# A change to a kernel

A Trainium2 kernel in Tile. Each change is traced through the code before it is run; then its result is given, and at the end why.

## The inputs

From the reference program:

~~~python
D_MODEL = 1024
BATCH = 1
SEQ = 2048
DEPTH = 1
DEC_BATCH = 8
DEC_SEQ = 4
PAST_LEN = 16384
PAGE_SIZE = 128
N_META = 16
D_MIX = D_MODEL
LRU_WIDTH = D_MIX // 2
LRU_HEADS = 8
LRU_HEAD_DIM = LRU_WIDTH // LRU_HEADS
LRU_C = 8.0
CONV_K = 4
SSD_INNER = D_MIX - LRU_WIDTH
SSD_HEAD_DIM = 64
SSD_HEADS = SSD_INNER // SSD_HEAD_DIM
SSD_GROUPS = 2
SSD_STATE = 128
SSD_CONV_DIM = SSD_INNER + 2 * SSD_GROUPS * SSD_STATE
SSD_CHUNK = 128
D_FF = 3 * D_MODEL
FFN_CONV_K = 3
P_IN = 2 * LRU_WIDTH + SSD_INNER + SSD_CONV_DIM + SSD_HEADS
EPS = 1e-6
kernel_name = "hymba_rglru_ssd_convffn_step"
_first_inputs = setup_inputs
_narrow_inputs = setup_inputs
~~~

The reference program's inputs, by name, type and shape:

~~~text
x_prompt: float32 [1, 2048, 1024]
x_sample: float32 [8, 4, 1024]
state_lru_conv: float32 [1, 8, 3, 512]
state_lru_h: float32 [1, 8, 512]
state_ssd_conv: float32 [1, 8, 3, 1024]
state_ssd: float32 [1, 8, 8, 64, 128]
state_ffn_conv: float32 [1, 8, 2, 6144]
meta_tokens: float32 [16, 1024]
norm_mix: float32 [1, 1024]
w_in: float32 [1, 1024, 2568]
lru_conv_w: float32 [1, 4, 512]
lru_conv_b: float32 [1, 512]
lru_wa: float32 [1, 8, 64, 64]
lru_ba: float32 [1, 512]
lru_wx: float32 [1, 8, 64, 64]
lru_bx: float32 [1, 512]
lru_a_param: float32 [1, 512]
lru_out_norm: float32 [1, 512]
ssd_conv_w: float32 [1, 4, 1024]
ssd_conv_b: float32 [1, 1024]
ssd_dt_bias: float32 [1, 8]
ssd_a_log: float32 [1, 8]
ssd_d: float32 [1, 8]
ssd_out_norm: float32 [1, 512]
w_out: float32 [1, 1024, 1024]
norm_ffn: float32 [1, 1024]
ffn_w_up: float32 [1, 1024, 6144]
ffn_conv_w: float32 [1, 3, 6144]
ffn_conv_b: float32 [1, 6144]
ffn_w_down: float32 [1, 3072, 1024]
norm_final: float32 [1024]
~~~

## The kernel

This version passes the check below. Parts that the changes do not touch are left out, as marked.

~~~python
import contextlib
import itertools
import math
import concourse.bass as bass
import concourse.tile as tile
from concourse import mybir
F32 = mybir.dt.float32
F32R = mybir.dt.float32r
BF16 = mybir.dt.bfloat16
AF = mybir.ActivationFunctionType
ALU = mybir.AluOpType
MUL, ADD, SUB, MAX = ALU.mult, ALU.add, ALU.subtract, ALU.max
PSUM = bass.MemoryType.PSUM
DRAM = bass.MemoryType.DRAM
P = 128
D = 1024
NS, NSS, NM = 8, 4, 16
SROWS = NS * NSS
MISC = SROWS + NM
NT = 16
EPS = 1e-6
GC1 = 0.044715
GC0 = math.sqrt(2.0 / math.pi)
PLAN_A = [["m", 0, 1], [2, 3, 4], [5, 6, 7], [8, 9, 10], [11, 12, 13], [14, 15]]
PLAN_B = [["m", 0, 1, 2, 3], [4, 5, 6, 7], [8, 9, 10, 11], [12, 13, 14, 15]]
NMAX = 384
SMALL = [("lcw", (4, 4)), ("lcb", (4,)), ("scw", (8, 4)), ("scb", (8,)), ("ba", (4,)), ("bx", (4,)), ("apar", (4,)), ("lon", (4,)), ("son", (4,)), ("dvec", (4,)), ("dtb", (8,)), ("alog", (8,)), ("st_lh", (4, 8)), ("st_lc", (4, 8, 3)), ("st_sc", (8, 8, 3)), ("w_dt", (8, 8)), ("U", (128,)), ("M1", (128,)), ("ones", (128,)), ("wa", (4, 128)), ("wx", (4, 128))]
SMALL_W = sum(math.prod(z) for _, z in SMALL)
NFMAX = 546
AHEAD = 2
START = len(PLAN_A[0])
START2 = 3 * START + 1
GT_BUFS = 2
LOADS_B1, LOADS_B, SPLITS_B = 4, 3, 3
SLOTS = {
    "first": {
        2: "dt_turn R0", 7: "seg0 decays R1", 9: "chunk20", 10: "gates0 misc0", 11: "gates1 misc1",
        12: "gates2 misc2 chunk30", 13: "chunk40 seg1 chunk21 gates3 R2", 14: "chunk31 norm0 scan lru0",
        15: "lru1 seg2 norm1 chunk41", 16: "chunk22 lru2", 17: "chunk32 lru3", 18: "chunk42 norm2 ssd0", 19: "ssd1",
        20: "ssd2 rstd0 ssd3", 22: "turn0", 23: "rstd1 turn1", 24: "turn2", 28: "turn3", 29: "turn4", 31: "turn5",
    },
    "mid": {
        1: "dt_turn", 2: "R0", 4: "decays", 6: "seg0 R1", 10: "gates0 chunk20", 11: "gates1 chunk30 seg1",
        12: "chunk40 R2 gates2", 13: "gates3 scan chunk21", 14: "chunk31 lru0", 15: "seg2 norm0 chunk41 lru1",
        16: "chunk22 norm1 lru2", 17: "lru3 chunk32", 18: "chunk42 ssd0 rstd0 norm2", 19: "ssd1", 20: "ssd2",
        21: "ssd3", 23: "rstd1 turn0", 25: "turn1 turn2", 27: "turn3", 29: "turn4", 31: "turn5",
    },
    "mid2": {
        1: "dt_turn", 2: "R0", 5: "decays", 6: "seg0 R1", 10: "chunk20 gates0", 11: "gates1 chunk30 seg1",
        12: "gates2 chunk40 R2", 13: "gates3 chunk21 scan", 14: "chunk31 lru0", 15: "seg2 lru1 chunk41 norm0",
        16: "chunk22 norm1 lru2", 17: "chunk32 lru3", 18: "chunk42 ssd0", 19: "ssd1", 20: "ssd2 rstd0", 21: "turn0",
        22: "ssd3", 23: "rstd1 turn1", 26: "turn2", 29: "turn3",
    },
    "last": {
        0: "dt_turn", 2: "R0", 5: "decays", 6: "seg0 R1", 9: "chunk20", 10: "gates0 chunk30 seg1",
        11: "gates1 chunk40", 12: "gates2 chunk21", 13: "gates3 scan chunk31", 14: "gain lru0",
        15: "chunk41 norm0 lru1", 16: "norm1 lru2", 17: "norm2 lru3", 19: "ssd0 ssd1", 20: "rstd0 ssd2",
        21: "turn0 turn1 ssd3", 22: "turn2 rstd1", 23: "turn3 turn4 norm3", 24: "turn5 norm4 turn6", 25: "turn7",
        26: "turn8", 27: "turn9",
    },
}
class Bag:
    pass
def build(tc, i, o):
    nc = tc.nc
    V, A, G, PE = nc.vector, nc.scalar, nc.gpsimd, nc.tensor
    ld = nc.sync.dma_start
    prog = []
    with contextlib.ExitStack() as es:
        es.enter_context(tc.manual_schedule(engines={mybir.EngineType.PE}))
        cp = es.enter_context(tc.tile_pool(name="const", bufs=1))
        wp = es.enter_context(tc.tile_pool(name="w", bufs=3))
        pp = es.enter_context(tc.tile_pool(name="ps", bufs=2, space=PSUM))
        hp = es.enter_context(tc.tile_pool(name="h", bufs=1))
        dp = es.enter_context(tc.tile_pool(name="scr", bufs=1, space=DRAM))
        xr = es.enter_context(tc.tile_pool(name="xr", bufs=1, side="right"))
        side = es.enter_context(contextlib.ExitStack())
        hh = side.enter_context(tc.tile_pool(name="hh", bufs=1, side="right"))
        phase = es.enter_context(contextlib.ExitStack())
        ja = phase.enter_context(tc.tile_pool(name="ja", bufs=1))
        junks = [lambda: ja.tile([P, D], BF16, name="junk", tag="junk")]
        raws = []
        def row_tile():
            return xr.tile([P, D], F32, name="x", tag="x", bufs=3)
        ident = cp.tile([P, P], F32, name="ident", tag="ident")
        gain = cp.tile([P, D], F32, name="gain", tag="gain")
        neghalf = cp.tile([P, 1], F32, name="neghalf", tag="neghalf")
        x2d = [dp.tile([P, D], F32, name=f"x2_{t}", tag=f"x2_{t}") for t in range(NT)]
        x2m = dp.tile([SROWS + 2, D], F32, name="x2_m", tag="x2_m")
        def psum(tag):
            return pp.tile([P, 512], F32, name=tag, tag=tag)
        def divide(hi, lo, raw, E=V):
            A.activation(hi, raw, AF.Copy)
            E.tensor_tensor(lo, raw, hi.bitcast(F32), op=SUB)
        class Plain:
            def __init__(self, src, room=lambda: wp.tile([P, 1024], F32, name="wraw", tag="wraw", bufs=2)):
                self.src, self.room = src, room
            def load(self):
                self.raw = self.room()
                ld(self.raw, self.src)
            def split(self, E=V):
                hi, lo = (wp.tile([P, 1024], F32R, name=nm, tag=nm) for nm in ("whi", "wlo"))
                divide(hi, lo, self.raw, E)
                self.out = hi, lo, self.raw
        def mms(ps, pairs):
            for k, (l, r) in enumerate(pairs):
                PE.matmul(ps, l, r, start=(k == 0), stop=(k == len(pairs) - 1))
        def group_mm(ps, w, h, n0, n1):
            mms(ps[:, :n1 - n0], [(w[z][:, c * P:(c + 1) * P], h[y][:, c, n0:n1])
                                  for c in range(8) for z, y in ((0, 0), (0, 1), (1, 0))])
        def tile_mm(ps, w2, yh, yl, ks, off, T, lo_last=False):
            seq = []
            for z, (wh, wl, _) in enumerate(w2):
                y = [[h[:, ks[2 * z + j], off:off + T] for h in (yh, yl)] for j in range(2)]
                w = [[h[:, j * 512:j * 512 + 512] for h in (wh, wl)] for j in range(2)]
                prs = [((y[j][0], w[j][0]), (y[j][0], w[j][1]), (y[j][1], w[j][0])) for j in range(2)]
                if lo_last:
                    prs = [(p[0], p[2]) for p in prs] + [(p[1],) for p in prs]
                seq += [m for p in prs for m in p]
            mms(ps[:T, :], seq)
        def rstd_tile():
            return hp.tile([P, 1], F32, name="rstd", tag="rstd", bufs=4)
        def sum_squares(x, rows, width, ss=None):
            if ss is None:
                ss = hp.tile([P, 1], F32, name="nss", tag="nss", bufs=4)
            A.activation(junks[-1]()[:rows, :width], x, AF.Square, accum_out=ss[:rows])
            return ss
        def rstd_of(ss, rows, width):
            r = rstd_tile()
            G.tensor_scalar(r[:rows], ss[:rows], 1.0 / width, EPS, op0=MUL, op1=ADD)
            G.tensor_tensor(r[:rows], r[:rows], neghalf[:rows], op=ALU.pow)
            return r
        class Normed:
            def __init__(self, tiles):
                self.tiles = tiles
                self.h = None
                self.x = {}
            def alloc(self):
                if self.h is None:
                    self.h = [hh.tile([P, 8, NFMAX], F32R, name=nm, tag=nm) for nm in ("hhi", "hlo")]
            def load(self, q):
                src, off, rows = self.tiles[q]
                x = self.x[q] = row_tile()
                v, load = src()
                if load:
                    ld(x[:rows], v)
                return x if load else v
            def norm(self, q, y=None):
                rows = self.tiles[q][2]
                if y is None:
                    y = self.load(q)
                x = self.x[q]
                r = rstd_of(sum_squares(y[:rows], rows, D), rows, D)
                V.scalar_tensor_tensor(x[:rows], y[:rows], r[:rows], gain[:rows], op0=MUL, op1=MUL)
            def turn(self, q, half):
                self.alloc()
                x = self.x[q]
                _, off, rows = self.tiles[q]
                hhi, hlo = self.h
                c0 = 4 * half
                ps = psum("tr")
                for c in range(4):
                    PE.transpose(ps[:, c * rows:(c + 1) * rows], x[:rows, (c0 + c) * P:(c0 + c + 1) * P],
                                 ident[:rows, :rows])
                pv = ps[:, 0:4 * rows].rearrange("p (c t) -> p c t", c=4)
                hv = hhi[:, c0:c0 + 4, off:off + rows]
                A.activation(hv, pv, AF.Copy)
                V.tensor_tensor(hlo[:, c0:c0 + 4, off:off + rows], pv, hv.bitcast(F32), op=SUB)
        class Halves:
            def __init__(self, tiles, pairs):
                self.tiles = tiles
                self.pairs = pairs
                self.h = None
                self.x = {}
            def norm(self, q):
                rows, load = self.tiles[q]
                x = self.x[q] = k.spare_row() if q == 3 else row_tile()
                y = load(x)
                r = rstd_of(sum_squares(y[:rows], rows, D), rows, D)
                V.scalar_tensor_tensor(x[:rows], y[:rows], r[:rows], gain[:rows], op0=MUL, op1=MUL)
            def turn(self, p, stage):
                if self.h is None:
                    self.h = [k.hb.tile([P, 2, 4, 256], F32R, name=f"h{z}", tag=f"h{z}") for z in range(7)]
# ... lines 184 to 192 left out
                def hi(z):
                    return self.h[z][:, 0, :, off:off + n]
                def lo(z):
                    return self.h[z][:, 1, :, off:off + n]
                def room():
                    return raws[-1]()[:, :4 * n].rearrange("p (c t) -> p c t", c=4)
                def given(z):
                    A.activation(hi(z), pv, AF.Copy)
                    V.tensor_tensor(lo(z), pv, hi(z).bitcast(F32), op=SUB)
                def own(z, raw, E=G):
                    A.activation(hi(z), raw, AF.Copy)
                    E.tensor_tensor(lo(z), raw, hi(z).bitcast(F32), op=SUB)
                if stage == 0:
                    self.t3 = room()
                    A.activation(self.t3, pv, AF.Copy)
                elif stage == 1:
                    self.t1 = room()
                    V.tensor_tensor(self.t1, self.t3, pv, op=SUB)
                    given(B11)
                elif stage == 2:
                    self.t2 = room()
                    V.tensor_tensor(self.t2, pv, self.t1, op=SUB)
                    V.tensor_tensor(self.t3, pv, self.t3, op=SUB)
                    given(B22)
                    own(T1, self.t1)
                    own(T3, self.t3)
                else:
                    t4 = room()
                    V.tensor_tensor(t4, pv, self.t2, op=SUB)
                    given(B21)
                    own(T2, self.t2)
                    own(T4, t4, V)
        def add(fn, *srcs):
            prog.append((fn, srcs))
        def weave(main, side):
            for k, (fn, srcs) in enumerate(main):
                add(fn, *srcs)
                for task in side.get(k, ()):
                    add(task)
            assert all(k < len(main) for k in side)
        k = Bag()
        for nm, v in list(locals().items()):
            if nm != "k":
                setattr(k, nm, v)
        k.tail = lambda: None
        h_b = Normed(b_tiles(k))
        phase_a(k, h_b)
        phase_b(k, h_b)
        flat = [s if hasattr(s, "load") else Plain(s) for fn, srcs in prog for s in srcs]
        loaded, split, used = 0, 0, 0
        early = sum(len(srcs) for _, srcs in prog[:k.begin_b]) + 2
        begin = contextlib.ExitStack()
        order = {mybir.EngineType.DVE, mybir.EngineType.Activation, mybir.EngineType.Pool}
        begin.enter_context(tc.manual_schedule(engines=order))
        for n, (fn, srcs) in enumerate(prog):
            if n < START:
                fn()
                continue
            if n == START2:
                begin.close()
            bound = len(flat) if n > k.begin_b else early
            b = n > k.begin_c
            while loaded < min(bound, used + len(srcs) + (LOADS_B if b else LOADS_B1 if n > k.begin_b else AHEAD)):
                flat[loaded].load()
                loaded += 1
            while split < min(bound, used + len(srcs) + (SPLITS_B if b else AHEAD if n >= START2 else 0)):
                flat[split].split(*(() if split else (G,)))
                split += 1
            ws = [z.out for z in flat[used:used + len(srcs)]]
            used += len(srcs)
            if fn is k.tail:
                end = es.enter_context(tc.manual_schedule(engines=order))
                continue
            fn(*ws)
def b_tiles(k):
    tiles, off = [], 0
    for t in PLAN_B[0]:
        rows = SROWS + 2 if t == "m" else P
        tiles.append((lambda t=t: (k.x2m if t == "m" else k.x2d[t], True), off, rows))
        off += rows
    return tiles
def b_halves(k, si):
    tiles, pairs = [], []
    for z, q in enumerate((0, 2, 1, 3)):
        def rows(x, q=q):
            k.ld(x, k.x2d[PLAN_B[si][q]])
            return x
        tiles.append((P, rows))
        if z % 2:
            pairs.append(((z - 1, 0), (z, 0), P, z // 2 * P))
    return k.Halves(tiles, pairs)
def softplus_small(k, pool, x, n):
    V, A = k.V, k.A
    def t(nm):
        return pool.tile([P, n], F32, name=nm, tag="sp_" + nm + str(n), bufs=1)
    ax, e, s, s2, p = t("ax"), t("e"), t("s"), t("s2"), t("p")
    V.scalar_tensor_tensor(ax, x, -1.0, x, op0=MUL, op1=MAX)
    A.activation(e, ax, AF.Exp, scale=-1.0)
    V.tensor_scalar(s, e, 2.0, None, op0=ADD)
    V.reciprocal(s, s)
    V.tensor_tensor(s, s, e, op=MUL)
    V.tensor_tensor(s2, s, s, op=MUL)
# ... lines 295 to 297 left out
    V.scalar_tensor_tensor(p, p, 1.0, s, op0=ADD, op1=MUL)
    V.tensor_scalar(ax, x, 0.0, None, op0=MAX)
    V.scalar_tensor_tensor(x, p, 2.0, ax, op0=MUL, op1=ADD)
G0 = 7 * NS
W0 = G0 + 3
def g7(z):
    return z[:, 0:G0].rearrange("p (b k) -> p b k", k=7)
def s4(z):
    return z.rearrange("p (b k) -> p b k", k=NSS)
def v8(z):
    return z.rearrange("p (h d) -> p h d", h=8)
def phase_a(k, h_b):
    V, A, G, PE, ld, i, o, psum, ident = k.V, k.A, k.G, k.PE, k.ld, k.i, k.o, k.psum, k.ident
    add, gain = k.add, k.gain
    c = {}
    E = Bag()
    def x_src(t):
        return i["x_misc"] if t == "m" else i["x_p"][t * P:(t + 1) * P, :]
    def columns(si):
        cols, off = [], 0
        for t in PLAN_A[si]:
            rows = MISC if t == "m" else P
            cols.append((t, off, rows))
            off += rows
        return cols, off
    norms = [k.Normed([(lambda t=t: (x_src(t), True), off, rows) for t, off, rows in columns(si)[0]])
             for si in range(len(PLAN_A))] + [h_b]
    def begin():
        rows = []
        for q in range(len(norms[0].tiles)):
            rows.append(norms[0].load(q))
            if q < 2:
                ld(*((gain, i["gmix"]) if q else (ident, i["ident"])))
        return rows
    def setup():
        ca = k.phase.enter_context(k.tc.tile_pool(name="ca", bufs=1))
        sp = k.phase.enter_context(k.tc.tile_pool(name="sa", bufs=2))
        E.ca, E.sp = ca, sp
        packed = ca.tile([P, SMALL_W], F32, name="packed", tag="packed")
        for z in (slice(0, SMALL_W - 1024), slice(SMALL_W - 1024, SMALL_W)):
            ld(packed[:, z], i["small"][:, z])
        pos = 0
        for nm, shp in SMALL:
            w = math.prod(shp)
            v = packed[:, pos:pos + w]
            if len(shp) == 2:
                v = v.rearrange("p (a b) -> p a b", a=shp[0])
            elif len(shp) == 3:
                v = v.rearrange("p (a b c) -> p a b c", a=shp[0], b=shp[1])
            c[nm] = v
            pos += w
        for nm, shp in (("Um", [MISC, MISC]), ("M1m", [MISC, MISC]), ("bmask", [MISC, 9]), ("sel", [16, 8])):
            c[nm] = ca.tile(shp, F32, name=nm, tag=nm)
            ld(c[nm], i[nm])
        for nm, shp, dt in (("wdt", [P, 8, 16], F32R), ("k2", [P, 4], F32), ("nk2", [P, 4], F32), ("hc", [P, 4], F32),
                            ("o_lc", [P, 4, 9, 3], F32), ("o_lh", [P, 4, 9], F32), ("o_sc", [P, 8, 9, 3], F32),
                            ("halo", [P, 12, 3], F32), ("M1r", [P, P], F32R), ("M1mr", [MISC, MISC], F32R)):
            c[nm] = ca.tile(shp, dt, name=nm, tag=nm)
        wdt, wraw = c["wdt"], c["w_dt"]
        V.tensor_copy(wdt[:, :, 0:8], wraw)
        V.tensor_tensor(wdt[:, :, 8:16], wraw, wdt[:, :, 0:8].bitcast(F32), op=SUB)
        V.tensor_copy(c["M1r"], c["M1"])
        V.tensor_copy(c["M1mr"], c["M1m"])
        A.activation(c["alog"], c["alog"], AF.Exp)
        V.tensor_scalar(c["alog"], c["alog"], -1.0, None, op0=MUL)
        for nm, f in (("scw", 0.5), ("scb", 0.5), ("ba", 0.5), ("bx", 0.5), ("apar", -1.0)):
# ... lines 364 to 368 left out
    x0 = []
    for q in range(len(norms[0].tiles)):
        add(lambda q=q: (q or x0.extend(begin()), norms[0].norm(q, x0[q])))
        for h in range(2 if q else 0):
            add(lambda q=q, h=h: norms[0].turn(q - 1, h))
    for h in range(2):
        add(lambda h=h: norms[0].turn(len(x0) - 1, h))
    add(setup)
    for si in range(len(PLAN_A)):
        phase_a_tile(k, E, c, si, columns(si), norms[si], norms[si + 1], x_src)
    def end():
        for nm in ("o_lc", "o_lh", "o_sc"):
            ld(o[nm], c[nm])
        ld(o["o_sp"], E.S)
    add(end)
def phase_a_tile(k, E, c, si, columns, norm, norm2, x_src):
    V, A, G, PE, ld, i, o, psum, ident = k.V, k.A, k.G, k.PE, k.ld, k.i, k.o, k.psum, k.ident
    first, last = si == 0, si == len(PLAN_A) - 1
    cols, N = columns
    nt = len(cols)
    W = (W0 + N - SROWS) if first else N + 3
    NC = W - 3
    main = []
    T_ = Bag()
    def tmp(nm, width=NMAX + 3, bufs=2, rows=P, tag=None):
        return E.sp.tile([rows, width], F32, name=nm, tag=tag or nm, bufs=bufs)
    def project(w):
        ps = psum("mm")
        k.group_mm(ps, w, norm.h, 0, N)
        return ps
    def conv(g, ps, w, b, st, st_out):
        buf = tmp("xr", bufs=2)
        if first:
            b8 = g7(buf)
            G.tensor_copy(b8[:, :, 0:3], st)
            G.memset(buf[:, G0:W0], 0.0)
            A.activation(b8[:, :, 3:7], s4(ps[:, 0:SROWS]), AF.Copy)
            A.activation(buf[:, W0:W], ps[:, SROWS:N], AF.Copy)
            G.tensor_copy(st_out[:, 0:NS, :], b8[:, :, 4:7])
        else:
            G.tensor_copy(buf[:, 0:3], c["halo"][:, g, :])
            A.activation(buf[:, 3:W], ps[:, :N], AF.Copy)
        G.tensor_copy(st_out[:, NS, :] if last else c["halo"][:, g, :], buf[:, W - 3:W])
        cv = tmp("cv", bufs=3)
        A.activation(cv[:, 3:W], buf[:, 3:W], AF.Identity, scale=w[:, 3:4], bias=b)
# ... lines 414 to 416 left out
    def dt_main():
        hhi, hlo = norm.h
        ps = psum("yy")
        for z in range(8):
            PE.matmul(ps[:16, :N], c["wdt"][:, z, :], hhi[:, z, :N], start=(z == 0), stop=False)
            PE.matmul(ps[:16, :N], c["wdt"][:, z, :], hlo[:, z, :N], start=False, stop=(z == 7))
        T_.dtT = tmp("dtT", NMAX, rows=16, tag="gq")
        A.activation(T_.dtT[:, :N], ps[:16, :N], AF.Copy)
    def dt_turn():
        dt = T_.dt = E.sp.tile([P, 3, 8], F32, name="dt", tag="dt")
# ... lines 427 to 434 left out
        T_.dtA = E.sp.tile([P, 3, 8], F32, name="dtA", tag="dtA")
        V.tensor_tensor(T_.dtA[:, :nt, :], dt[:, :nt, :], c["alog"][:, None, :].to_broadcast([P, nt, 8]), op=MUL)
        dh = E.sp.tile([P, 3, 8], F32R, name="dh", tag="dh")
        dl = E.sp.tile([P, 3, 8], F32, name="dl", tag="dl")
# ... lines 439 to 441 left out
    def masks(q):
        return (c["Um"], c["M1m"]) if cols[q][0] == "m" else (c["U"], c["M1"])
    def decays():
# ... lines 445 to 455 left out
        if first:
            T = MISC
            dm = E.sp.tile([T, 9, 8], F32, name="dtm", tag="dtm", bufs=1)
# ... lines 459 to 469 left out
    def make_R(q):
        T = cols[q][2]
        R = T_.R[q] = [E.sp.tile([P, 8 * P], F32R, name=nm, tag=nm, bufs=1) for nm in ("Rhi", "Rlo")]
        dh, dl = T_.dsp
        for r, d in zip(R, (dh, dl)):
            G.tensor_tensor(r[:T, 0:8 * T].rearrange("p (h t) -> p h t", h=8),
                            masks(q)[0][:, None, :].to_broadcast([T, 8, T]),
                            d[:T, q, :, None].to_broadcast([T, 8, T]), op=MUL)
    def seg(q):
        T = cols[q][2]
        m1 = c["M1mr"] if cols[q][0] == "m" else c["M1r"]
        L = T_.L[q] = tmp("L", 8 * P, bufs=1)
        for g in range(2):
            gs = slice(g * 4 * T, (g + 1) * 4 * T)
            ps = psum("sg")
            for z, R in enumerate(T_.R[q]):
                PE.matmul(ps[:T, 0:4 * T], m1, R[:T, gs], start=(z == 0), stop=(z == 1))
            A.activation(L[:T, gs], ps[:T, 0:4 * T], AF.Exp)
    T_.xbc = []
    def xbc_main(j):
        def fn(w):
            cv = conv(4 + j, project(w), c["scw"][:, j, :], c["scb"][:, j:j + 1], c["st_sc"][:, j], c["o_sc"][:, j])
            th = tmp("th", bufs=2)
            A.activation(th[:, 3:W], cv[:, 3:W], AF.Tanh)
            xo = tmp(f"xbc{j}", NMAX, bufs=1)
            if first:
                V.scalar_tensor_tensor(s4(xo[:, 0:SROWS]), g7(th)[:, :, 3:7], 1.0, g7(cv)[:, :, 3:7], op0=ADD, op1=MUL)
                V.scalar_tensor_tensor(xo[:, SROWS:N], th[:, W0:W], 1.0, cv[:, W0:W], op0=ADD, op1=MUL)
            else:
                V.scalar_tensor_tensor(xo[:, :N], th[:, 3:W], 1.0, cv[:, 3:W], op0=ADD, op1=MUL)
            T_.xbc.append(xo)
        return fn
    T_.q = [Bag() for _ in cols]
    def chunk2(q):
# ... lines 504 to 516 left out
        Gm = E.sp.tile([P, 2, P], F32, name="Gm", tag="Gm", bufs=1)
# ... lines 518 to 527 left out
    def gsl(g):
        return slice(256 * g, 256 * g + 256)
    def misc_blocks(b0, b1):
        t, off, T = cols[0]
        Q, xbc = T_.q[0], T_.xbc
        if b0 == 0:
            Q.psi, Q.psi2 = psum("yy"), psum("yy")
            Q.cm = []
            for g in range(2):
                cm = tmp("cm", NMAX, bufs=1, tag=f"sacc{g}").rearrange("p (b t) -> p b t", b=NS)
                Q.cm.append(cm)
                G.memset(cm, 0.0)
                for b in range(NS):
                    A.activation(cm[:, b, 4 * b:4 * b + 4], xbc[6 + g][:, off + 4 * b:off + 4 * b + 4], AF.Copy)
        for b in range(b0, b1):
            bm = tmp("bm", NMAX, rows=MISC, tag="gq")[:, 0:256]
            V.tensor_scalar(bm, Q.bt[:T], c["bmask"][:, b:b + 1], None, op0=MUL)
            psn = psum("tr")
            for g in range(2):
                PE.matmul(psn[:, gsl(g)], bm[:, g * P:(g + 1) * P], Q.xdd[:T, gsl(g)], start=True, stop=True)
            if b == NS:
                E.S = tmp("S", 512, bufs=1)
                V.tensor_copy(E.S, psn)
                continue
            s = tmp("sst", 512, bufs=3, tag="xo")
            ld(s, i["st_ss"][b])
            for g in range(2):
                PE.matmul((Q.psi2 if g else Q.psi)[:T, 0:256], Q.cm[g][:, b, :], s[:, gsl(g)],
                          start=(b == 0), stop=(b == NS - 1))
            tot = Q.etot[:, 8 * b:8 * b + 8]
            G.tensor_tensor(v8(s[:, :]), v8(s[:, :]), tot[:, :, None].to_broadcast([P, 8, 64]), op=MUL)
            V.tensor_tensor(s, s, psn, op=ADD)
            ld(o["o_ss"][b], s)
    def chunk3(q):
        t, off, T = cols[q]
        Q, xbc = T_.q[q], T_.xbc
        psy = psum("sg" if t == "m" else "yy")
        for h in range(8):
            z = (h % 2) * 64
            PE.matmul(psy[z:z + 64, h // 2 * T:(h // 2 + 1) * T], Q.xdt[:T, h * 64:(h + 1) * 64], Q.L3[:, h, :],
                      start=True, stop=True)
        if q == 0:
            T_.ys = E.sp.tile([P, 4, NMAX], F32, name="ys", tag="ys", bufs=1)
# ... lines 571 to 575 left out
        else:
            psi = psum("yy")
            for g in range(2):
                PE.matmul(psi[:T, gsl(g)], xbc[6 + g][:, off:off + T], E.S[:, gsl(g)], start=True, stop=True)
            V.tensor_tensor(v8(yt[:T]), v8(psi[:T, :]), Q.ecs[:, :, None].to_broadcast([T, 8, 64]), op=MUL)
        for j in range(4):
# ... lines 582 to 585 left out
    def chunk4(q):
        t, off, T = cols[q]
        Q, xbc = T_.q[q], T_.xbc
        if t != "m":
            psn = psum("yy")
            for g in range(2):
                PE.matmul(psn[:, gsl(g)], Q.bt[:T, g * P:(g + 1) * P], Q.xdd[:T, gsl(g)], start=True, stop=True)
            V.tensor_tensor(E.S, E.S, psn, op=ADD)
        pst = psum("tr")
# ... lines 595 to 598 left out
    T_.xc, T_.h = {}, []
    def lru_main(j):
        def fn(w):
            T_.xc[j] = conv(j, project(w), c["lcw"][:, j, :], c["lcb"][:, j:j + 1], c["st_lc"][:, j], c["o_lc"][:, j])
        return fn
    def lru_gates(j):
        if j == 0:
            T_.a4 = E.sp.tile([P, 4, NMAX + 3], F32, name="a4", tag="a4", bufs=1)
            T_.m4 = E.sp.tile([P, 4, NMAX + 3], F32, name="m4", tag="m4", bufs=1)
# ... lines 608 to 610 left out
        psa, psx = psum("sg"), psum("sg")
        PE.matmul(psa[:, :NC], c["wa"][:, j, :], xc[:, 3:W], start=True, stop=True)
        PE.matmul(psx[:, :NC], c["wx"][:, j, :], xc[:, 3:W], start=True, stop=True)
        A.activation(th[:, 3:W], psa[:, :NC], AF.Tanh, scale=0.5, bias=c["ba"][:, j:j + 1])
        A.activation(thi[:, 3:W], psx[:, :NC], AF.Tanh, scale=0.5, bias=c["bx"][:, j:j + 1])
# ... lines 616 to 619 left out
        V.scalar_tensor_tensor(m4[:, j, 3:W], thi[:, 3:W], 1.0, th[:, 3:W], op0=ADD, op1=MUL)
        T_.h.append(xi)
    def lru_scan():
        a4, m4, hc = T_.a4, T_.m4, c["hc"]
        A.activation(m4[:, :, 3:W], m4[:, :, 3:W], AF.Sqrt)
        for j in range(4):
# ... lines 626 to 636 left out
            G.tensor_copy(hc[:, j:j + 1], h[:, W - 1:W])
            if last:
                G.tensor_copy(c["o_lh"][:, j, NS:NS + 1], h[:, W - 1:W])
    def finish(part, j, y, gv):
        if part == 0 and j == 0:
            T_.y = [E.sp.tile([P, 8, NMAX], F32R, name=nm, tag=nm, bufs=1) for nm in ("yhi", "ylo")]
            T_.sacc = [tmp(f"sacc{z}", NMAX, bufs=1) for z in range(2)]
        yhi, ylo = T_.y
        sacc = T_.sacc[part]
        z = 4 * part + j
        A.activation(yhi[:, z, :N], y, AF.Identity, scale=gv[:, j:j + 1])
        V.scalar_tensor_tensor(ylo[:, z, :N], y, gv[:, j:j + 1], yhi[:, z, :N].bitcast(F32), op0=MUL, op1=SUB)
        if j == 0:
            A.activation(sacc[:, :N], y, AF.Square)
        else:
            sq = tmp("gq", NMAX)
            A.activation(sq[:, :N], y, AF.Square)
            G.tensor_tensor(sacc[:, :N], sacc[:, :N], sq[:, :N], op=ADD)
    def gate_main(j):
        def fn(w):
            ps = project(w)
            gt, sq = tmp("gt", NMAX, bufs=GT_BUFS), tmp("gq", NMAX)
            T_.gt = getattr(T_, "gt", {})
            T_.gt[j] = gt
            A.activation(gt[:, :N], ps[:, :N], AF.Copy)
            A.activation(sq[:, :N], ps[:, :N], AF.Square)
            V.scalar_tensor_tensor(sq[:, :N], sq[:, :N], 1.0 / GC1, gt[:, :N], op0=ADD, op1=MUL)
            A.activation(sq[:, :N], sq[:, :N], AF.Tanh, scale=GC0 * GC1)
            V.scalar_tensor_tensor(gt[:, :N], sq[:, :N], 1.0, gt[:, :N], op0=ADD, op1=MUL)
        return fn
    def lru_out(j):
        gt, h = T_.gt[j], T_.h[j]
        if first:
            V.scalar_tensor_tensor(s4(gt[:, 0:SROWS]), s4(gt[:, 0:SROWS]), 0.5, g7(h)[:, :, 3:7], op0=MUL, op1=MUL)
            V.scalar_tensor_tensor(gt[:, SROWS:N], gt[:, SROWS:N], 0.5, h[:, W0:W], op0=MUL, op1=MUL)
        else:
            V.scalar_tensor_tensor(gt[:, :N], gt[:, :N], 0.5, h[:, 3:W], op0=MUL, op1=MUL)
        finish(0, j, gt[:, :N], c["lon"])
    def z_main(j):
        def fn(w):
            ps = project(w)
            gt, sq = tmp("gt", NMAX, bufs=GT_BUFS), tmp("gq", NMAX)
            T_.gt[j] = gt
            A.activation(gt[:, :N], ps[:, :N], AF.Copy)
            A.activation(sq[:, :N], ps[:, :N], AF.Tanh, scale=0.5)
            V.scalar_tensor_tensor(gt[:, :N], sq[:, :N], 1.0, gt[:, :N], op0=ADD, op1=MUL)
        return fn
    def ssd_out(j):
        y = T_.ys[:, j, :N]
        V.scalar_tensor_tensor(y, T_.gt[j][:, :N], 0.5, y, op0=MUL, op1=MUL)
        finish(1, j, y, c["son"])
    T_.rs = {}
    def out_rstd(part):
        ps = psum("yy")
        for q, (t, off, T) in enumerate(cols):
            PE.matmul(ps[:T, q:q + 1], T_.sacc[part][:, off:off + T], c["ones"][:, 0:1], start=True, stop=True)
        for q, (t, off, T) in enumerate(cols):
            r = T_.rs[part, q] = k.hp.tile([P, 1], F32, name="ors", tag="ors", bufs=8)
            V.tensor_scalar(r[:T], ps[:T, q:q + 1], 1.0 / 512, EPS, op0=MUL, op1=ADD)
            G.tensor_tensor(r[:T], r[:T], k.neghalf[:T], op=ALU.pow)
    T_.xo = {}
    def out_main(half, part, q):
        hcol = slice(half * 512, half * 512 + 512)
        def fn(*w):
            t, off, T = cols[q]
            if w:
                T_.w2 = w
            if part == 0:
                x = T_.xo[q] = tmp("xo", 512, bufs=3)
                ld(x[:T], x_src(t)[:, hcol])
            ps = psum("mm")
            k.tile_mm(ps, T_.w2, T_.y[0], T_.y[1], range(4 * part, 4 * part + 4), off, T)
            x = T_.xo[q]
            V.scalar_tensor_tensor(x[:T], ps[:T, :], T_.rs[part, q][:T], x[:T], op0=MUL, op1=ADD)
            if part == 1:
                if t == "m":
                    ld(k.x2m[0:SROWS, hcol], x[0:SROWS, :])
                    ld(k.x2m[SROWS:SROWS + 2, hcol], x[MISC - 2:MISC, :])
                else:
                    ld(k.x2d[t][:, hcol], x)
        return fn
    for j in range(8):
        main.append((xbc_main(j), (i["w_in"][12 + j],)))
    main.insert(int(first), (dt_main, ()))
    for j in range(4):
        main.append((lru_main(j), (i["w_in"][j],)))
    for j in range(4):
        main.append((gate_main(j), (i["w_in"][4 + j],)))
    for j in range(4):
        main.append((z_main(j), (i["w_in"][8 + j],)))
    for half in range(2):
        for part in range(2):
            for q in range(nt):
                main.append((out_main(half, part, q), () if q else tuple(i["w_out"][half, part, z] for z in range(2))))
    S = SLOTS["first" if first else "last" if last else "mid2" if len(norm2.tiles) < 3 else "mid"]
    nn = len(norm2.tiles)
    tasks = {"dt_turn": dt_turn, "decays": decays, "scan": lru_scan}
    for p in range(2):
        tasks[f"rstd{p}"] = lambda p=p: out_rstd(p)
    for q in range(nt):
        for nm, fn in (("R", make_R), ("seg", seg), ("chunk2", chunk2), ("chunk3", chunk3), ("chunk4", chunk4)):
            tasks[f"{nm}{q}"] = lambda q=q, fn=fn: fn(q)
    for j in range(4):
        for nm, fn in (("gates", lru_gates), ("lru", lru_out), ("ssd", ssd_out)):
            tasks[f"{nm}{j}"] = lambda j=j, fn=fn: fn(j)
    if first:
        for z in range(3):
            tasks[f"misc{z}"] = lambda z=z: misc_blocks(3 * z, 3 * z + 3)
    if last:
        tasks["gain"] = lambda: ld(k.gain, i["gffn"])
    for q in range(nn):
        tasks[f"norm{q}"] = lambda q=q: norm2.norm(q)
        for h in range(2):
            tasks[f"turn{2 * q + h}"] = lambda q=q, h=h: norm2.turn(q, h)
    side = {slot: [tasks.pop(nm) for nm in names.split()] for slot, names in S.items()}
    assert not tasks
    k.weave(main, side)
F0 = 6 * NS
UW = F0 + 2 + 512
NB = 4
NBLK = 24 // NB
def phase_b(k, h_b):
    V, A, G, PE, ld, i, o, psum = k.V, k.A, k.G, k.PE, k.ld, k.i, k.o, k.psum
    c = {}
    E = Bag()
    def setup():
        k.phase.close()
        cb = k.phase.enter_context(k.tc.tile_pool(name="cb", bufs=1))
        E.sp = k.phase.enter_context(k.tc.tile_pool(name="sb", bufs=2))
        for nm, shp in (("fcw", [P, 48, 3]), ("fcb", [P, 48]), ("sel4", [P, SROWS])):
            c[nm] = cb.tile(shp, F32, name=nm, tag=nm)
            ld(c[nm], i[nm])
        c["o_fc"] = cb.tile([P, 48, 9, 2], F32, name="o_fc", tag="o_fc")
        ld(c["o_fc"][:, :, 0:NS, :], i["st_fc"])
        turn = itertools.count()
        k.raws.append(lambda: tmp("cu"[next(turn) % 2], UW, CB)[:, :512])
        k.spare_row = lambda: tmp("wraw2", D, 2)
        k.junks.append(lambda: tmp("c", UW, CB).bitcast(BF16))
    CB, PARTS = 3, 7
    def tmp(nm, width, bufs):
        return E.sp.tile([P, width], F32, name=nm, tag=nm, bufs=bufs)
    k.begin_b = len(k.prog)
    k.add(setup)
    kept = {kk: [k.dp.tile([P, 2, 512], F32, name=f"wk{kk}_{z}", tag=f"wk{kk}_{z}") for z in range(4)]
            for kk in range(24)}
    def E_tile(nm, n, bufs):
        return E.sp.tile([P, 2, n], F32R, name=nm, tag=nm, bufs=bufs)
    class Value:
        late = True
        def __init__(self, kk):
            self.kk = kk
        def load(self):
            self.raw = tmp("wraw2", 1024, 2)
            ld(self.raw[:, 512:1024], i["w_up"][24 + self.kk, :, 512:1024])
        def split(self, E=V):
            hl = self.out = E_tile("ws", 512, PARTS)
            k.divide(hl[:, 0], hl[:, 1], self.raw[:, 512:1024], E)
    class Kept:
        late = True
        def __init__(self, kk, z):
            self.kk, self.z = kk, z
        def load(self):
            self.out = E_tile("ws", 512, PARTS)
            ld(self.out.bitcast(F32), kept[self.kk][self.z])
        def split(self, E=V):
            pass
    class Sums:
        def __init__(self, kk):
            room = {} if not kk else {"room": k.row_tile}
            self.kk = kk
            self.parts = []
            self.g = k.Plain(i["w_up"][kk], **room)
            self.v = k.Plain(i["w_up"][24 + kk], **({"room": lambda: tmp("wraw2", D, 2)} if kk else {}))
        def add(self):
            g0, g1, v0, v1 = (x.raw[:, y:y + 512] for x in (self.g, self.v) for y in (0, 512))
            G.tensor_tensor(v1, v0, v1, op=ADD)
            G.tensor_tensor(v0, g0, v0, op=SUB)
            G.tensor_tensor(g0, v1, g0, op=SUB)
            G.tensor_tensor(g1, g1, g0, op=SUB)
            self.raw = g0, v0, v1, g1
        def part(self, z):
            hl = E_tile("ws", 512, PARTS)
            k.divide(hl[:, 0], hl[:, 1], self.raw[z])
            self.parts.append(hl)
        def keep(self):
            for z in range(4):
                ld(kept[self.kk][z], self.parts[z].bitcast(F32))
    S = []
    for si in range(len(PLAN_B)):
        t = Bag()
        t.si, t.first = si, si == 0
        t.N = NFMAX if t.first else 256
        t.u0 = F0 if t.first else 0
        t.W = t.u0 + 2 + 512
        t.qs = PLAN_B[si]
        t.acc, t.p, t.pm, t.ss = {}, {}, {}, {}
        t.banks = itertools.cycle(("sg", "tr") if t.first else ("sg",))
        t.norm = h_b if t.first else b_halves(k, si)
        S.append(t)
    def load_acc(t, q):
        z = "m" if q == "m" else [z for z in t.qs if z != "m"][q]
        if z == "m":
            x = tmp("wraw2", D, 2)
            ld(x[:SROWS], k.x2m[0:SROWS])
        else:
            x = tmp("acc", D, 5)
            ld(x, k.x2d[z])
        t.acc[q] = (z, x)
    def product(t, wts, z):
        ps = psum(next(banks))
        h = t.norm.h[z]
        k.mms(ps[:, :256], [(wts[y1][:, n * P:(n + 1) * P], h[:, y2, n, :])
                            for n in range(4) for y1, y2 in ((0, 0), (0, 1), (1, 0))])
        return ps[:, :256]
    def halves(w, y):
        return [w[z][:, y * 512:(y + 1) * 512] for z in range(2)]
    B11, B21, B22, T4, T1, T2, T3 = range(7)
    def put(u, half, ps, s):
        V.tensor_tensor(u[:, 2 + 256 * half:258 + 256 * half], s, ps, op=ADD)
    def whole(t, g, tag, w):
        u = tmp("u", UW, 3)
        u6 = u[:, 0:F0].rearrange("p (b k) -> p b k", k=6)
        for n0, n1 in ((0, 274), (274, NFMAX)):
            ps = psum(tag)
            k.group_mm(ps, w, t.norm.h, n0, n1)
            if n0 == 0:
                A.activation(u6[:, :, 2:6], s4(ps[:, 0:SROWS]), AF.Copy)
                A.activation(u[:, F0:F0 + n1 - SROWS], ps[:, SROWS:n1], AF.Copy)
            else:
                A.activation(u[:, F0 + n0 - SROWS:t.W], ps[:, :n1 - n0], AF.Copy)
        return conv(t, g, u)
    def whole_g(t, kk):
        def fn(w):
            t.cg = whole(t, kk, "mm", w)
            A.activation(t.cg[:, 2:t.W], t.cg[:, 2:t.W], AF.Gelu_apprx_tanh)
        return fn
    def whole_v(t, kk):
        def fn(w):
            join(t, kk, t.cg, whole(t, 24 + kk, "yy", w))
        return fn
    def join(t, kk, cg, cv):
        W = t.W
        ph = t.p[kk] = E_tile("ph", 512, 6)
        if t.first:
            t.pm[kk] = tmp("pm", SROWS, 6)
            def v6(z):
                return z[:, 0:F0].rearrange("p (b k) -> p b k", k=6)[:, :, 2:6]
            V.tensor_tensor(s4(t.pm[kk]), v6(cg), v6(cv), op=MUL)
        p = cv[:, t.u0 + 2:W]
        V.tensor_tensor(p, cg[:, t.u0 + 2:W], p, op=MUL)
        k.divide(ph[:, 0], ph[:, 1], p)
    banks = itertools.cycle(("mm", "tr", "yy"))
    def first_part(t, kk):
        def fn(w):
            q = t.cur = Bag()
            q.kk = kk
            ps = product(t, halves(w, 0), B11)
            q.s1 = tmp("s1", 256, 1)
            A.activation(q.s1, ps, AF.Copy)
            ps = product(t, halves(w, 1), B21)
            q.ug = tmp("u", UW, 3)
            put(q.ug, 0, ps, q.s1)
        return fn
# ... lines 900 to 914 left out
    def third_part(t, kk):
        def fn():
            q = t.prev
            put(q.uv, 0, product(t, (q.v[:, 0], q.v[:, 1]), T4), q.s3)
            cv = conv(t, 24 + kk, q.uv)
            put(q.ug, 1, product(t, (q.w4[:, 0], q.w4[:, 1]), B22), q.s2)
            cg = conv(t, kk, q.ug)
            A.activation(cg[:, 2:t.W], cg[:, 2:t.W], AF.Gelu_apprx_tanh)
            join(t, kk, cg, cv)
        return fn
# ... lines 925 to 938 left out
    def down_mms(t, b, q, js, ps):
        first, last = js[0] == 0, js[-1] == NB - 1
        seq = []
        for j in js:
            y = [t.p[b * NB + j][:, z2, q * P:(q + 1) * P] for z2 in range(2)]
            wh, wl = (t.w2[j // 2][z2][:, j % 2 * 512:j % 2 * 512 + 512] for z2 in range(2))
            seq += [(y[0], wh), (y[0], wl), (y[1], wh)]
        for n, (l, r) in enumerate(seq):
            PE.matmul(ps, l, r, start=first and n == 0, stop=last and n == len(seq) - 1)
    def down_add(t, b, half, q, ps):
        xv = t.acc[q][1][:, half * 512:half * 512 + 512]
        V.tensor_tensor(xv, xv, ps, op=ADD)
        if b == NBLK - 1:
            t.ss[q, half] = k.sum_squares(xv, P, 512, t.sums[:, 2 * q + half:2 * q + half + 1])
    def down(t, b, half, q):
        def fn(*w):
            if w:
                t.w2 = w
            ps = psum(next(t.banks))
            if q == "m":
                samples(t, b, half, ps)
                return
            down_mms(t, b, q, range(NB), ps)
            down_add(t, b, half, q, ps)
        return fn
    def down_all(t, b):
        def early(*w):
            t.w2 = w
            t.open = [psum(("mm", "yy")[q % 2]) for q in range(4)]
            for q in range(4):
                down_mms(t, b, q, range(NB - 1), t.open[q])
        def late(q):
            down_mms(t, b, q, [NB - 1], t.open[q])
            down_add(t, b, 0, q, t.open[q])
        return [(early, tuple(i["w_down"][0, b * NB // 2 + y] for y in range(NB // 2))),
                (down(t, b, 0, "m"), ())] + [(lambda q=q: late(q), ()) for q in range(4)]
    def store(t, q):
        z, x = t.acc[q]
        rows = SROWS if z == "m" else P
        ss = [t.ss[q, h] for h in range(2)]
        r = k.rstd_tile()
        G.tensor_scalar(r[:rows], ss[0][:rows], 1.0 / D, EPS, op0=MUL, op1=ADD)
        G.tensor_scalar(r[:rows], ss[1][:rows], 1.0 / D, r[:rows], op0=MUL, op1=ADD)
        G.tensor_tensor(r[:rows], r[:rows], k.neghalf[:rows], op=ALU.pow)
        dst = o["y_s"] if z == "m" else o["y_p"][z * P:(z + 1) * P, :]
        for h in range(2):
            hs = slice(h * 512, h * 512 + 512)
            V.scalar_tensor_tensor(x[:rows, hs], x[:rows, hs], r[:rows], k.gain[:rows, hs], op0=MUL, op1=MUL)
            ld(dst[:, hs], x[:rows, hs])
    def samples(t, b, half, ps):
        hs = slice(half * 512, half * 512 + 512)
        for j in range(NB):
# ... lines 991 to 998 left out
        if b == NBLK - 1 and half == 1:
            load_acc(t, "m")
            x = t.acc["m"][1]
            for h in range(2):
# ... lines 1003 to 1006 left out
                t.ss["m", h] = k.sum_squares(x[:SROWS, hs], SROWS, 512, t.sums[:, 8 + h:9 + h])
    def downs(t, b, half, **room):
        r = []
        for n, q in enumerate((["m"] if t.first else []) + [0, 1, 2, 3]):
            r.append((down(t, b, half, q), () if n else tuple(
                k.Plain(i["w_down"][half, b * NB // 2 + y], **room) for y in range(NB // 2))))
        return r
    add = k.add
    def due(kk, b0):
        r = [(b, half) for b in range(NBLK - 2) for half in range(2) if kk == NB * b + b0 + half]
        return r + [(NBLK - 2, 0)] * (kk == 21)
    def accs(t):
        t.sums = k.hp.tile([P, 10], F32, name="sums", tag="sums", bufs=2)
        for q in range(4):
            load_acc(t, q)
    def first_super_tile(t):
# ... lines 1023 to 1044 left out
        def end():
            k.side.close()
            t.banks = itertools.cycle(("sg", "mm", "yy"))
            k.hb = k.es.enter_context(k.tc.tile_pool(name="hb", bufs=1, side="right", reuse_waits="tile"))
# ... lines 1049 to 1069 left out
        last = t is S[-1]
# ... lines 1071 to 1079 left out
            def ring():
                return E_tile("ws", 512, PARTS).bitcast(F32).rearrange("p a b -> p (a b)")
# ... lines 1082 to 1084 left out
        side = {}
# ... lines 1086 to 1091 left out
        for n, (fn, srcs) in enumerate(rest):
# ... lines 1093 to 1106 left out
OUTS = {
# ... lines 1108 to 1110 left out
def layout(inp):
# ... lines 1112 to 1115 left out
    def chan(v, g):
        return v.reshape((g, P) + v.shape[1:]).swapaxes(0, 1)
    a["x_p"] = inp["x_prompt"][0]
    a["x_misc"] = np.concatenate([inp["x_sample"].reshape(SROWS, D), inp["meta_tokens"]], 0)
    w_in = inp["w_in"][0]
# ... lines 1121 to 1142 left out
    for nm, w in (("wa", inp["lru_wa"][0]), ("wx", inp["lru_wx"][0])):
# ... lines 1144 to 1159 left out
    same = (blk[:, None] == blk[None, :]).astype(f)
# ... lines 1161 to 1163 left out
    a["sel"] = np.tile(np.eye(8, dtype=f), (2, 1))
    a["sel4"] = np.tile(np.eye(SROWS, dtype=f), (P // SROWS, 1))
# ... lines 1166 to 1169 left out
    def seq(z, k):
        z = np.asarray(z).reshape(P, -1, 9, k).transpose(2, 3, 1, 0).reshape(9, k, -1)
        return z[NS][None, None], z[:NS][None]
# ... lines 1173 to 1181 left out
def kernel(**inputs):
    import concourse.bacc as _bacc
    from concourse.bass_utils import run_bass_kernel_spmd as _run
    arrays = layout(inputs)
    nc = _bacc.Bacc("TRN2", target_bir_lowering=False, num_devices=1)
    i = {k: nc.dram_tensor("in_" + k, a.shape, mybir.dt.from_np(a.dtype), kind="ExternalInput").ap()
         for k, a in arrays.items()}
    o = {k: nc.dram_tensor("out_" + k, s, F32, kind="ExternalOutput").ap() for k, s in OUTS.items()}
    with tile.TileContext(nc) as tc:
        build(tc, i, o)
    r = _run(nc, [{"in_" + k: a for k, a in arrays.items()}], core_ids=[0]).results[0]
    return unlayout({k: r["out_" + k] for k in OUTS})
~~~

## The check

Each version is built for the chip and then run in the instruction-level simulator with its race detector on. The run must end, and the outputs must be finite and agree with the reference within bounds. A version can fail by a data race, a semaphore race, a deadlock, NaN or inf, wrong values, a read of memory that it has not written, or a refusal by the build. The simulator fills memory that was never written with NaN and refuses most reads of bytes that still belong to an earlier tile. Tile gives a tile its slot at its first write; tiles of one tag take their slots in the order in which the code first writes them, while other ready work may be reordered; a deadlock over slots is found when the kernel is built.

## Change 1, to the kernel above

~~~diff
--- before.py
+++ after.py
@@ -31,7 +31,7 @@
 START = len(PLAN_A[0])
 START2 = 3 * START + 1
 GT_BUFS = 2
-LOADS_B1, LOADS_B, SPLITS_B = 4, 3, 3
+LOADS_B1, LOADS_B, SPLITS_B, KEPT_AHEAD = 4, 3, 3, 4
 SLOTS = {
     "first": {
         2: "dt_turn R0", 7: "seg0 decays R1", 9: "chunk20", 10: "gates0 misc0", 11: "gates1 misc1",
@@ -54,7 +54,7 @@
     "last": {
         0: "dt_turn", 2: "R0", 5: "decays", 6: "seg0 R1", 9: "chunk20", 10: "gates0 chunk30 seg1",
         11: "gates1 chunk40", 12: "gates2 chunk21", 13: "gates3 scan chunk31", 14: "gain lru0",
-        15: "chunk41 norm0 lru1", 16: "norm1 lru2", 17: "norm2 lru3", 19: "ssd0 ssd1", 20: "rstd0 ssd2",
+        15: "chunk41 norm0 lru1", 16: "norm1 lru2", 17: "norm2 lru3", 19: "ssd0 ssd1", 20: "rstd0 ssd2 swap",
         21: "turn0 turn1 ssd3", 22: "turn2 rstd1", 23: "turn3 turn4 norm3", 24: "turn5 norm4 turn6", 25: "turn7",
         26: "turn8", 27: "turn9",
     },
@@ -75,7 +75,7 @@
         dp = es.enter_context(tc.tile_pool(name="scr", bufs=1, space=DRAM))
         xr = es.enter_context(tc.tile_pool(name="xr", bufs=1, side="right"))
         side = es.enter_context(contextlib.ExitStack())
-        hh = side.enter_context(tc.tile_pool(name="hh", bufs=1, side="right"))
+        pa = side.enter_context(tc.tile_pool(name="pa", bufs=1, side="right"))
         phase = es.enter_context(contextlib.ExitStack())
         ja = phase.enter_context(tc.tile_pool(name="ja", bufs=1))
         junks = [lambda: ja.tile([P, D], BF16, name="junk", tag="junk")]
@@ -102,6 +102,40 @@
                 hi, lo = (wp.tile([P, 1024], F32R, name=nm, tag=nm) for nm in ("whi", "wlo"))
                 divide(hi, lo, self.raw, E)
                 self.out = hi, lo, self.raw
+        kept, late = {}, []
+        class Kept:
+            rooms = itertools.cycle("wwwxr")
+            def __init__(self, key, src):
+                self.key, self.plain = key, Plain(src)
+                self.ahead = KEPT_AHEAD
+            def load(self):
+                if self.key not in kept:
+                    kept[self.key] = [dp.tile([P, 1024], F32, name=f"{nm}_{self.key}", tag=f"{nm}_{self.key}")
+                                      for nm in ("khi", "klo")]
+                    self.plain.load()
+                    return
+                room = next(self.rooms)
+                if room == "w":
+                    parts = [wp.tile([P, 1024], F32R, name=nm, tag=nm) for nm in ("whi", "wlo")]
+                elif room == "x":
+                    parts = [pa.tile([P, 1024], F32R, name=nm, tag=nm) for nm in ("xhi", "xlo")]
+                else:
+                    parts = [wp.tile([P, 1024], F32, name="wraw", tag="wraw", bufs=2).bitcast(F32R) for z in range(2)]
+                self.plain = None
+                for part, src in zip(parts, kept[self.key]):
+                    ld(part.bitcast(F32), src)
+                self.out = (*parts, None)
+            def split(self, E=V):
+                if self.plain is None:
+                    return
+                self.plain.split(E)
+                self.out = self.plain.out
+                store()
+                late.extend((z, part.bitcast(F32)) for z, part in zip(kept[self.key], self.out))
+        def store():
+            for dst, src in late:
+                A.dma_start(dst, src)
+            late.clear()
         def mms(ps, pairs):
             for k, (l, r) in enumerate(pairs):
                 PE.matmul(ps, l, r, start=(k == 0), stop=(k == len(pairs) - 1))
@@ -131,13 +165,15 @@
             G.tensor_tensor(r[:rows], r[:rows], neghalf[:rows], op=ALU.pow)
             return r
         class Normed:
-            def __init__(self, tiles):
+            def __init__(self, tiles, last=False):
                 self.tiles = tiles
+                self.last = last
                 self.h = None
                 self.x = {}
             def alloc(self):
                 if self.h is None:
-                    self.h = [hh.tile([P, 8, NFMAX], F32R, name=nm, tag=nm) for nm in ("hhi", "hlo")]
+                    pool, n = (k.hh, NFMAX) if self.last else (pa, NMAX)
+                    self.h = [pool.tile([P, 8, n], F32R, name=nm, tag=nm) for nm in ("hhi", "hlo")]
             def load(self, q):
                 src, off, rows = self.tiles[q]
                 x = self.x[q] = row_tile()
@@ -235,7 +271,7 @@
             if nm != "k":
                 setattr(k, nm, v)
         k.tail = lambda: None
-        h_b = Normed(b_tiles(k))
+        h_b = Normed(b_tiles(k), True)
         phase_a(k, h_b)
         phase_b(k, h_b)
         flat = [s if hasattr(s, "load") else Plain(s) for fn, srcs in prog for s in srcs]
@@ -252,7 +288,10 @@
                 begin.close()
             bound = len(flat) if n > k.begin_b else early
             b = n > k.begin_c
-            while loaded < min(bound, used + len(srcs) + (LOADS_B if b else LOADS_B1 if n > k.begin_b else AHEAD)):
+            while loaded < bound:
+                ahead = LOADS_B if b else LOADS_B1 if n > k.begin_b else getattr(flat[loaded], "ahead", AHEAD)
+                if loaded >= used + len(srcs) + (ahead if n >= START2 else AHEAD):
+                    break
                 flat[loaded].load()
                 loaded += 1
             while split < min(bound, used + len(srcs) + (SPLITS_B if b else AHEAD if n >= START2 else 0)):
@@ -708,22 +747,25 @@
             k.tile_mm(ps, T_.w2, T_.y[0], T_.y[1], range(4 * part, 4 * part + 4), off, T)
             x = T_.xo[q]
             V.scalar_tensor_tensor(x[:T], ps[:T, :], T_.rs[part, q][:T], x[:T], op0=MUL, op1=ADD)
+            k.store()
             if part == 1:
                 if t == "m":
-                    ld(k.x2m[0:SROWS, hcol], x[0:SROWS, :])
-                    ld(k.x2m[SROWS:SROWS + 2, hcol], x[MISC - 2:MISC, :])
+                    k.late.append((k.x2m[0:SROWS, hcol], x[0:SROWS, :]))
+                    k.late.append((k.x2m[SROWS:SROWS + 2, hcol], x[MISC - 2:MISC, :]))
                 else:
-                    ld(k.x2d[t][:, hcol], x)
+                    k.late.append((k.x2d[t][:, hcol], x))
+            if half == 1 and part == 1 and q == nt - 1:
+                k.store()
         return fn
     for j in range(8):
-        main.append((xbc_main(j), (i["w_in"][12 + j],)))
+        main.append((xbc_main(j), (k.Kept(12 + j, i["w_in"][12 + j]),)))
     main.insert(int(first), (dt_main, ()))
     for j in range(4):
-        main.append((lru_main(j), (i["w_in"][j],)))
+        main.append((lru_main(j), (k.Kept(j, i["w_in"][j]),)))
     for j in range(4):
-        main.append((gate_main(j), (i["w_in"][4 + j],)))
+        main.append((gate_main(j), (k.Kept(4 + j, i["w_in"][4 + j]),)))
     for j in range(4):
-        main.append((z_main(j), (i["w_in"][8 + j],)))
+        main.append((z_main(j), (k.Kept(8 + j, i["w_in"][8 + j]),)))
     for half in range(2):
         for part in range(2):
             for q in range(nt):
@@ -743,6 +785,10 @@
         for z in range(3):
             tasks[f"misc{z}"] = lambda z=z: misc_blocks(3 * z, 3 * z + 3)
     if last:
+        def swap():
+            k.side.close()
+            k.hh = k.side.enter_context(k.tc.tile_pool(name="hh", bufs=1, side="right", reuse_waits="tile"))
+        tasks["swap"] = swap
         tasks["gain"] = lambda: ld(k.gain, i["gffn"])
     for q in range(nn):
         tasks[f"norm{q}"] = lambda q=q: norm2.norm(q)
~~~

### Trace

1. The diff, hunk by hunk:
 - `KEPT_AHEAD = 4` joins the load constants.
 - The "last" slots gain `swap` at main index 20.
 - Pool `hh` is replaced by `pa` (right side, inside `side`).
 - New class `Kept` uses DRAM tiles `khi_*`/`klo_*`, tags `whi`/`wlo` (3 slots each), `xhi`/`xlo` (1 slot each) and `wraw` (2 slots). New `store()` sends queued DMAs from ACT.
 - `Normed` takes `last`. Its tiles become 384 wide in `pa`, or 546 wide in `k.hh` for `h_b`.
 - `h_b` is constructed with `True`.
 - The load loop chooses its lead per source through `ahead`.
 - `out_main` queues its x2 stores in `late` and calls `k.store()`. The 16 `w_in` sources become `Kept`.
 - The task `swap` closes `side` and opens `hh`.

2. New names. `kept`, `late`, `Kept`, `store` and `pa` are locals of `build` before `for nm, v in list(locals().items())`, so `k` carries them. `phase_b` has its own local `kept` and `Kept`, which do not collide. `k.hh` is set by `swap` at index 20, and `h_b.alloc()` first runs in `turn0` at index 21. Defined in time.

3. Does `swap` free `pa` while it is in use? The last readers of `norm.h` are `dt_main` and the projections. In "last" the main list has 1 + 8 + 12 = 21 entries before `out_main`, indices 0 to 20. `weave` adds the side tasks after main 20, so z_main(3) has been written. The `xhi`/`xlo` tiles belong to w_in reloads, and the last of those is consumed at index 20. `reuse_waits="tile"` covers pending readers. Closed.

4. Width 384: does a first-part column overflow? PLAN_A[0] has 48 + 128 + 128 = 304 columns and the others at most 384. `h_b` has 34 + 4·128 = 546 and keeps NFMAX. Closed.

5. Deferred x2 stores. Could a phase B load read x2 before its store is written? Each part-1 `out_main` queues its store, the next `out_main` flushes it, and the final one flushes itself through `if half == 1 and part == 1 and q == nt - 1`. In the last group `norm0` to `norm4` read x2m and x2d 0 to 3, which come from groups 0 and 1 and were flushed there. The `xo` tag has three slots: the half-0 tile q=2 has its store issued in (1,0,0), and its slot is next needed in (1,0,2). No read precedes its write in code.

6. The DRAM copies. `split` in group 0 extends `late` with hi and lo, and the next split or `out_main` issues them. The last, z_main(3), flushes in out_main(0,0,0). The reload of the first key comes in group 0's second half of `out_main`, after every store is issued. ACT issues plain copies here with both sides 4-byte, and the Trainium skill's DMA page allows an uncast DMA from ACT. Tile orders the DRAM access. Good.

7. Slot order of `whi` at the change of group. Before, every `whi`/`wlo` was first written in `split`, hence in flat order. Now `Kept.load` writes them on reload (`ld(part.bitcast(F32), src)`), while `Plain` w_out tiles are still first written in `split`. In the main loop the load loop runs before the split loop. Question: can a reload of the next group take a slot ahead of a w_out that is needed sooner?

8. Run at the end of group 0 (nt = 3). Call the w_out sources w0 to w7, in the order (half, part) = (0,0): w0,w1; (0,1): w2,w3; (1,0): w4,w5; (1,1): w6,w7. The next group's w_in are K0, K1, and so on.
 - At out_main(0,1,q=0): used = w2, len(srcs) = 2. Loads with lead 2 reach w5 and stop at w6, which is `Plain`. Splits with lead 2 reach w5. `whi` order so far: w2, w3, w4, w5.
 - At (0,1,q=1) and q=2: used = w4, len 0, limit w4+2; no load, no split.
 - At (1,0,q=0): used = w4, len 2. Loads: w6 and w7 (positions w4+2 and w4+3, below w4+4). Next `flat[loaded]` is K0 with `ahead` 4: the limit is w4 + 2 + 4, so K0 (w4+4) and K1 (w4+5) load too, and K2 (w4+6) stops.
 - Only then does the split loop run: limit w4 + 4, so w6 and w7 are split now.

9. Which rooms do K0 and K1 take? `rooms = itertools.cycle("wwwxr")` advances only on a reload, because the group-0 path returns before `next(self.rooms)`. K0 is the first reload, so it gets "w", and K1 gets "w". The code order of first writes in `whi` and `wlo` is therefore w4, w5, K0, K1, w6, w7.

10. Assign the three slots. w4 takes a, w5 takes b, and K0 takes c once w2 and w3 are done. K1 needs a release, and the next tiles free are w4 and w5, after all three out_main(1,0,q). K1 takes one of those and w6 the other. w7 must then have the slot of K0, K1 or w6.
 - K0 is released after `project` of the next group's xbc_main(0), and K1 after xbc_main(1).
 - w6 is released after out_main(1,1,q=2), whose `tile_mm` loops over both entries of `w2`, w6 and w7.

11. Could reordering save it? `tc.manual_schedule(engines={mybir.EngineType.PE})` holds for the whole build, so PE runs out_main(1,1) before the next group's projections. Its first q needs w7's hi and lo. Thus w7 waits for K0, K1 or w6; w6 waits for the matmuls with w7; K0 and K1 wait for PE to pass those same matmuls. The tiles of one tag are first written in code order, so w6 and w7 cannot go ahead of K0 and K1. Other engines being free to reorder gives nothing. The cycle is closed.

12. Check that the earlier over-subscription in passing code is not the same thing. At (0,1,q=0), w2 to w5 are split before their use, four tiles on three slots; there the waiter w5 is used after w2 and w3, so slots free in use order. A lead of three would have loaded only K0 before w6 and w7, and w6 and w7 would have taken the slots of w4 and w5. The second early reload is what breaks it.

13. Remaining places. Within group 0, z3's `whi` slot is wanted by w2's split at out_main(0,0,0) before its store is written in code; the store depends only on the split of z3 and ACT is not in manual order there, so it drains. Room "r" takes both `wraw` slots, which matters only later.

14. Weighing: the cycle at the change from group 0 to group 1 is fixed by code order, three slots and PE's manual order, so it does not depend on the schedule. Slot deadlocks show when the kernel is built, before any data is compared. No other fault was found. The forecast is a deadlock over the `whi`/`wlo` slots.

Verdict before the run: it deadlocks (chance of passing: 5 in 100).

### Result

The version deadlocked.

~~~text
DeadlockException: Deadlock detected!
Tile xhi_2368 (needed by I-2370, InstDMACopy from kernel.py::126) is waiting for a slot of tag 'xhi' (without tag= or offset=, a tile's tag is its name) of pool 'pa' (bufs=1); all of that tag's slots are held by xhi_2078.
Tile xlo_2369 (needed by I-2371, InstDMACopy from kernel.py::126) is waiting for a slot of tag 'xlo' (without tag= or offset=, a tile's tag is its name) of pool 'pa' (bufs=1); all of that tag's slots are held by xlo_2079.
Tile xr_2307 (needed by I-2308, InstTensorCopy from kernel.py::448) is waiting for a slot of tag 'xr' (without tag= or offset=, a tile's tag is its name) of pool 'sa' (bufs=2); all of that tag's slots are held by xr_2183, xr_2261.
Tile whi_2007 (needed by I-2009, InstActivation from kernel.py::93) is waiting for a slot of tag 'whi' (without tag= or offset=, a tile's tag is its name) of pool 'w' (bufs=3); all of that tag's slots are held by whi_1995, whi_1999, whi_2003.
Tile wraw_2155 (needed by I-2157, InstDMACopy from kernel.py::126) is waiting for a slot of tag 'wraw' (without tag= or offset=, a tile's tag is its name) of pool 'w' (bufs=2); all of that tag's slots are held by wraw_1993, wraw_2154.
Tile x_3207 (needed by I-3208, InstDMACopy from kernel.py::182) is waiting for a slot of tag 'x' (without tag= or offset=, a tile's tag is its name) of pool 'xr' (bufs=3); all of that tag's slots are held by x_1720, x_2999, x_3080.
Tile xo_3312 (needed by I-3313, InstDMACopy from kernel.py::745) is waiting for a slot of tag 'xo' (without tag= or offset=, a tile's tag is its name) of pool 'sa' (bufs=3); all of that tag's slots are held by xo_2011, xo_2028, xo_2051.
If the tiles on a line above must be live at the same time, raise bufs= for their tag or give some of them another tag.
  line 1236, in kernel: with tile.TileContext(nc) as tc:
~~~

## Trying a fix

Steps 8 to 11 found it. whi_1995 and whi_1999 are K0 and K1, whi_2003 is w6, and whi_2007, w7's split at I-2009, waits for them. A repair must write w6 and w7 first; only the driver's load loop sees both orders.

~~~diff
--- before.py
+++ after.py
@@ -293,4 +293,8 @@
                 if loaded >= used + len(srcs) + (ahead if n >= START2 else AHEAD):
                     break
+                if getattr(flat[loaded], "key", None) in kept:
+                    while split < loaded:
+                        flat[split].split()
+                        split += 1
                 flat[loaded].load()
                 loaded += 1
~~~

The first writes of `whi` and `wlo` become w4, w5, w6, w7, K0, K1, the order in which PE uses them, so three slots suffice; the early reloads stay. Splits of w6 and w7 were due in that same pass, so no tile is added. The `wraw` pair of room "r" also follows flat order, even where the cycle starts a group with it. Left over are faults hidden until now, in `swap` or the deferred stores. Chance of passing: 77 in 100.

The patched version passed the check.

The pass confirms that the order of first writes was the fault: `while split < loaded` lets pending sources split before a reload takes a slot. It cures that, keeps the lead of four and adds no order beyond flat order; reloads give up going ahead of the w_out splits. "only the driver's load loop sees both orders" is too narrow: the split loop beside it reads the same `flat`, `used` and `split`. "A repair must write w6 and w7 first" is too strong: a tag of their own for the early reloads, if SBUF has the room, or step 12's lead of three would also break this cycle; neither was run. The cycle of rooms never starts a group with room "r": each later group makes 20 reloads and the cycle has five rooms, so every such group starts with room "w". The patched version was not run on a chip.

## Why change 1 failed

Tiles of one tag are first written in code order, and `manual_schedule` holds PE to code order, so a tag whose tiles PE frees must be first written in an order that its slots can serve. Before the change only `split` wrote `whi` and `wlo`, in source order, while `load` wrote `wraw`. The new `ld(part.bitcast(F32), src)` in `load` took that protection away.

On a chip. The build stops while the instructions are being ordered, so no program exists and nothing reaches a chip.

The trace in hindsight. The forecast was right. One count in the trace is false: step 1 speaks of 16 `w_in` sources, but `main` takes 20, eight for `xbc_main` and four each for `lru_main`, `gate_main` and `z_main`, as step 3's own 1 + 8 + 12 implies; the forecast did not rest on it. Steps 8 to 11 decided it. Step 12's lead of three is not run. Step 13's late store of z3 stands unchanged in the patched version, which passed. The swap in step 3 and the deferred x2 stores in step 5 are likewise settled for the simulator by that pass.

To carry over. When a prefetch starts to write a tag that until then only a later stage wrote, list that tag's first writes in code order across the boundary and check that no tile has to wait for slots that are all held by tiles which an engine held to code order frees only after it has used the waiting tile. One tile that is needed later may go first where the remaining slots still serve the sooner ones.
